# A change to a kernel

A Trainium2 kernel in Tile. Each change is traced through the code before it is run; then its result is given, and at the end why.

## The inputs

From the reference program:

~~~python
D_MODEL = 1024
BATCH = 1
SEQ = 256
DEPTH = 1
D_MIX = D_MODEL
D_LRU = D_MIX // 2
D_ATTN = D_MIX - D_LRU
N_LRU_BLOCKS = 8
LRU_BLOCK = D_LRU // N_LRU_BLOCKS
CONV_WIDTH = 4
LRU_C = 8.0
N_HEADS = 8
HEAD_DIM = D_ATTN // N_HEADS
MOBA_BLOCK = 256
MOBA_TOPK = 3
Q_CHUNK = 32
REL_BUCKETS = 32
REL_MAX_DIST = 128
N_GROUPS = 4
EXPERTS_PER_GROUP = 8
N_EXPERTS = N_GROUPS * EXPERTS_PER_GROUP
EXPERT_TOPK = 2
D_EXPERT = 256
MOE_ROWS = 128
LN_EPS = 1e-5
DEEPNORM_ALPHA = (2.0 * DEPTH) ** 0.25
DEEPNORM_BETA = (8.0 * DEPTH) ** -0.25
N_MOD = 6
D_IN_PROJ = 2 * D_LRU + 3 * D_ATTN
kernel_name = 'hymba_rglru_moba_hmoe_deepnorm_layer'
~~~

The reference program's inputs, by name, type and shape:

~~~text
x: float32 [1, 256, 1024]
c: float32 [1, 1024]
w_ada: float32 [1, 1024, 6144]
b_ada: float32 [1, 6144]
w_in: float32 [1, 1024, 2560]
conv_w: float32 [1, 4, 512]
conv_b: float32 [1, 512]
w_gate_a: float32 [1, 8, 64, 64]
b_gate_a: float32 [1, 8, 64]
w_gate_x: float32 [1, 8, 64, 64]
b_gate_x: float32 [1, 8, 64]
lru_lambda: float32 [1, 512]
rel_bias: float32 [32, 8]
norm_lru_g: float32 [1, 512]
norm_attn_g: float32 [1, 512]
w_out: float32 [1, 1024, 1024]
ln1_g: float32 [1, 1024]
ln1_b: float32 [1, 1024]
w_router_group: float32 [1, 1024, 4]
b_router_group: float32 [1, 4]
w_router_expert: float32 [1, 1024, 32]
b_router_expert: float32 [1, 32]
w1: float32 [1, 32, 1024, 256]
w3: float32 [1, 32, 1024, 256]
w2: float32 [1, 32, 256, 1024]
ln2_g: float32 [1, 1024]
ln2_b: float32 [1, 1024]
~~~

## The kernel

This version passes the check below. Parts that the changes do not touch are left out, as marked.

~~~python
import math
from contextlib import ExitStack
import numpy as np
import concourse.bass as bass
import concourse.tile as tile
from concourse import mybir
from concourse._compat import with_exitstack
F32 = mybir.dt.float32
F32R = mybir.dt.float32r
BF = mybir.dt.bfloat16
I32 = mybir.dt.int32
U32 = mybir.dt.uint32
AF = mybir.ActivationFunctionType
OP = mybir.AluOpType
AX = mybir.AxisListType
PSUM = bass.MemoryType.PSUM
DRAM = bass.MemoryType.DRAM
S, D = 256, 1024
H, DH = 8, 64
NE, DE = 32, 256
KD = D // 128
EPS = 1e-5
ALPHA = 2.0 ** 0.25
LRU_C = 8.0
NEG = -1e30
NB = 32
MAXD = 128
NS, RS = 4, 9
U128, U64, U32N = 7, 8, 8
UA, UB, UC = 1, 1 + U128, 1 + U128 + U64
NU = 1 + U128 + U64 + U32N
class Pack:
    def __init__(self):
        self.cols, self.at, self.n = [], {}, 0
    def put(self, name, a):
        a = np.asarray(a)
        b = np.zeros((128, a.shape[1]), np.float32)
        b[:a.shape[0]] = a
        self.at[name] = (self.n, a.shape[1])
        self.n += a.shape[1]
        self.cols.append(b)
    def array(self):
        return np.ascontiguousarray(np.concatenate(self.cols, 1))
def buckets():
    rel = np.arange(384) - 127
    n = np.maximum(rel, 0)
    half = NB // 2
    big = half + np.floor(np.log(np.maximum(n, 1) / half) / math.log(MAXD / half) * half + 1e-9).astype(int)
    bucket = np.where(n < half, n, np.minimum(big, NB - 1))
    oh = np.zeros((NB + 1, 384))
    oh[bucket, np.arange(384)] = rel >= 0
    oh[NB] = rel < 0
    return oh
def shape_constants(k):
    p = np.arange(128)
    e = np.arange(NE)
    k.put("before", (p[:, None] < p[None, :]).astype(np.float32))
    k.put("e", np.tile(e, (128, 1)))
    k.put("grp", np.tile(e // 8, (128, 1)))
    k.put("seg", np.tile(np.concatenate([(e > 0)] * 3), (128, 1)))
    k.put("p", p[:, None])
    k.put("p2", 2 * p[:, None] + np.arange(2)[None, :])
def pack_inputs(i):
# ... lines 64 to 68 left out
    a.put("iota", np.tile(p, (128, 1)))
    a.put("slot", p[:, None] + 128 * np.arange(NU)[None, :])
    a.put("ubase", np.tile(128 * np.arange(NU), (128, 1)))
    prior = np.stack([i["b_router_expert"][0], np.repeat(i["b_router_group"][0], NE // 4)])
    a.put("prow", np.tile(prior.reshape(1, -1), (128, 1)))
# ... lines 74 to 94 left out
PAR = {"cw": 0, "cb": 16, "ba": 20, "bx": 24, "lam": 28, "gl": 32, "ga": 36}
def arrays_of(inputs):
    i = {k: np.asarray(v) for k, v in inputs.items()}
    a, b, wg, rb, ln = pack_inputs(i)
    r = {k: np.ascontiguousarray(i[k]) for k in ("x", "w_ada", "w_in", "w_out", "w1", "w3", "w2")}
    r["b_ada"] = np.ascontiguousarray(i["b_ada"].reshape(12, 512))
    r["pack_a"], r["pack_b"], r["w_gate"], r["rb"], r["ln"] = a.array(), b.array(), wg, rb, ln
    return r, a.at, b.at
@with_exitstack
def layer(ctx: ExitStack, tc: tile.TileContext, at_a, at_b, x, w_ada, b_ada, w_in, w_out, w1, w3, w2,
          pack_a, pack_b, w_gate, rb, ln, out, dbg=None):
    nc = tc.nc
    te, ve, se, ge, sy = nc.tensor, nc.vector, nc.scalar, nc.gpsimd, nc.sync
    dbg = dbg or {}
    def dump(name, ap):
        if name in dbg:
            sy.dma_start(dbg[name], ap)
    cst = ctx.enter_context(tc.tile_pool(name="cst", bufs=1))
    drm = ctx.enter_context(tc.tile_pool(name="drm", bufs=1, space=DRAM))
    ctx.enter_context(tc.manual_schedule())
    psc = ctx.enter_context(ExitStack())
    psa = psc.enter_context(tc.tile_pool(name="psa", bufs=1, space=PSUM, reuse_waits="tile"))
    psp = psc.enter_context(tc.tile_pool(name="psp", bufs=3, space=PSUM, reuse_waits="tile"))
    psx_ = ctx.enter_context(ExitStack())
    psx = psx_.enter_context(tc.tile_pool(name="psx", bufs=4, space=PSUM, side="right", reuse_waits="tile"))
    chain = ctx.enter_context(ExitStack())
    tmp = chain.enter_context(tc.tile_pool(name="tmp", bufs=2, side="right", reuse_waits="tile"))
    ch = chain.enter_context(tc.tile_pool(name="ch", bufs=1, side="right", reuse_waits="tile"))
    mox = ctx.enter_context(tc.tile_pool(name="mox", bufs=1))
    front = ctx.enter_context(ExitStack())
    misc = front.enter_context(tc.tile_pool(name="mis", bufs=1, reuse_waits="tile")).tile([128, 4096], F32, name="misc")
    early = ctx.enter_context(ExitStack())
    split_pool = early.enter_context(tc.tile_pool(name="spl", bufs=1, reuse_waits="tile"))
    ul = split_pool.tile([128, 2, KD, 256], F32R, name="ul")
    arena = cst.tile([128, 28672], F32, name="arena")
    X = arena[:, 20480:28672]
    def slot(i):
        return arena[:, i * 4096:(i + 1) * 4096]
    def t4(i):
        return X[:, 4096 + i * 1024:4096 + (i + 1) * 1024].rearrange("p (a b) -> p a b", a=4)
    turn = [0]
    def bank(pool=None):
        turn[0] += 1
        return (pool or (psx, psp)[turn[0] % 2]).tile([128, 512], F32, name="b")
    def abank():
        return psa.tile([128, 512], F32, name="a")
    xt = ch.tile([128, 2, D], F32, name="xt")
    pka = cst.tile([128, pack_a.shape[1]], F32, name="pka")
    pkb = ch.tile([128, pack_b.shape[1]], F32, name="pkb")
    wgt = misc[:, 0:1024]
    brows = misc[:, 2048:3072].rearrange("p (g n) -> p g n", g=2)
    def A(name):
        o, w = at_a[name]
        return pka[:, o:o + w]
    def K(name, rows=128):
        o, w = at_b[name]
        return pkb[:rows, o:o + w]
    def P(name, m, n=1):
        o = at_a["par"][0] + PAR[name] + m
        return pka[:, o:o + n]
# ... lines 155 to 157 left out
    def load(s, src):
        n, w = src.shape[1:]
        t = (slot(s) if isinstance(s, int) else s).rearrange("p (k n) -> p k n", k=n)
        for h in range(2):
            q = slice(h * n // 2, (h + 1) * n // 2)
            sy.dma_start(t[:, q], src[:, q])
        return t
    def load_vec(v, q, s):
        return load(s, ada[:, 4 * q:4 * q + 4, v * D:(v + 1) * D])
    def load_ada(g, q, s):
        return load(s, ada[:, 2 * q:2 * q + 2, g * 2048:(g + 1) * 2048])
    def load_win(j, s):
        return load(s, win[:, :, j * 512:(j + 1) * 512])
    def load_wo(j, s):
        return load(s, wov[:, 4 * j:4 * j + 4])
    se.dma_start(pka, pack_a)
    rbt = misc[:NB + 1, 3072:3464]
    sy.dma_start(xt[:, 0], x[0, 0:128])
    se.dma_start(rbt, rb)
    sy.dma_start(xt[:, 1], x[0, 128:256])
    AD, W = {}, {}
    V1 = {}
# ... lines 180 to 185 left out
    negh = cst.tile([128, 2], F32, name="negh")
    ve.memset(negh, -0.5)
    ones32 = ch.tile([128, 32], F32, name="ones32")
    ve.memset(ones32, 1.0)
    avg = ch.tile([128, 1], F32, name="avg")
    ve.memset(avg, 1.0 / (32 * 512))
    inv32 = ch.tile([128, 1], F32, name="inv32")
    ve.memset(inv32, 1.0 / 32)
    onesf = ch.tile([128, 128], F32, name="onesf")
    ge.memset(onesf, 1.0)
    oneb = ch.tile([128, 128], BF, name="oneb")
    ge.memset(oneb, 1.0)
    def rstd_of(dst, var):
        ve.tensor_scalar(dst, var, EPS, None, op0=OP.add)
        ge.tensor_tensor(dst, dst, negh[:, :dst.shape[1]], op=OP.pow)
    def stats(src):
        st = tmp.tile([128, 2, 6], F32, name="bst")
        mv = tmp.tile([128, 2], F32, name="bmv", bufs=4)
        rs = tmp.tile([128, 1], F32, name="brs", bufs=4)
        for h in range(2):
            ve.bn_stats(st[:, h], src[h] if isinstance(src, (list, tuple)) else src[:, h * 512:(h + 1) * 512])
        ve.bn_aggr(mv, st)
        rstd_of(rs, mv[:, 1:2])
        return mv, rs
    sil = ch.tile([128, KD], F32, name="sil")
    se.activation(sil, A("c"), AF.Tanh, scale=0.5)
    ve.tensor_scalar(sil, sil, 0.5, 0.5, op0=OP.mult, op1=OP.add)
    ve.tensor_mul(sil, sil, A("c"))
    cd = ch.tile([128, KD, 32], F32, name="cd")
    ve.tensor_copy(cd, sil[:, :, None].to_broadcast([128, KD, 32]))
    sel4 = ident[:, 0:128:32]
    pv = bank(psp)
    te.matmul(pv[:H, :384], rbt[:, 384:392], rbt[:, 0:384], start=True, stop=True)
    vr = misc[:H, 2048:2432]
    nx = ch.tile([128, 2, D], F32, name="nx")
    nxT = [bank(psx) for _ in range(4)]
    for i in range(2):
        mv, rs = stats(xt[:, i])
# ... lines 224 to 228 left out
    for b in range(4):
        q = slice(2 * b, 2 * b + 2)
        n = nxT[b].rearrange("p (k t) -> p k t", k=2)
        se.activation(ul[:, 0, q], n, AF.Copy)
        ve.tensor_copy(nT[:, q], n)
        ve.tensor_sub(ul[:, 1, q], n, ul[:, 0, q])
    ve.tensor_copy(vr, pv[:H, :384])
    vrd = drm.tile([H, 384], F32, name="vrd")
    se.dma_start(vrd, vr)
    T = X[:, 0:2048].rearrange("p (h j) -> p h j", h=H)
    hb = ch.tile([128, 8], F32, name="hb")
    ge.tensor_scalar(hb, P("ba", 0, 8), 0.5, None, op0=OP.mult)
    sp = ch.tile([128, 6, 4], F32, name="sp")
# ... lines 242 to 244 left out
    ve.tensor_tensor(a_, a_, lam, op=OP.max)
    se.activation(w_, a_, AF.Exp, scale=-1.0)
    ge.tensor_scalar(s_, w_, 2.0, None, op0=OP.add)
# ... lines 248 to 256 left out
    ge.tensor_scalar(acc_, acc_, 2.0, None, op0=OP.mult)
    ge.tensor_add(r_, r_, acc_)
    cs = ch.tile([128, 2, 4], F32, name="cs")
    ge.tensor_scalar(cs[:, 0], r_, -0.5 * LRU_C, None, op0=OP.mult)
    ge.tensor_scalar(cs[:, 1], r_, 0.5 * LRU_C, None, op0=OP.mult)
    def vec_cols(v):
        pa = abank()
        for k in range(KD):
            for j in range(4):
                te.matmul(pa[32 * j:32 * j + 32, 0:256], cd[:, k], V1[v, k // 4][:, k % 4, j * 256:(j + 1) * 256],
                          start=(k == 0), stop=(k == KD - 1), skip_group_check=True, tile_position=(0, 32 * j))
        r = tmp.tile([128, 256], F32, name="row", bufs=1)
        ve.tensor_copy(r, pa[:, 0:256])
        p = bank(psp if v else psx)
        for s in range(2):
            te.matmul(p[:, s:8:2], r[:, s * 128:(s + 1) * 128], sel4, start=True, stop=True)
        return p[:, 0:8]
    mod1 = ch.tile([128, 2, 8], F32, name="mod1")
# ... lines 275 to 277 left out
    def rows_of(w, scale=None):
        units.extend((w, k, scale) for k in range(KD))
    def ahead(n):
        while len(split) < min(n, len(units)):
            w, k, scale = units[len(split)]
            t = split_pool.tile([128, 2, 512], F32R, name="w", bufs=4)
            if scale is None:
                se.activation(t[:, 0], w[:, k], AF.Copy)
                ve.tensor_sub(t[:, 1], w[:, k], t[:, 0])
            else:
                se.activation(t[:, 0], w[:, k], AF.Copy, scale=scale[:, k:k + 1])
                ve.scalar_tensor_tensor(t[:, 1], w[:, k], scale[:, k:k + 1], t[:, 0], op0=OP.mult, op1=OP.subtract)
            split.append(t)
    def half(bs, m):
        return bs[m // 2][:, (m % 2) * 256:(m % 2) * 256 + 256]
    parts3 = ((0, 0), (0, 1), (1, 0))
    def proj_T(u, pool, after=None):
        bs = [bank(pool) for _ in range(2)]
        for k in range(KD):
            ahead(u + k + 4)
            t = split[u + k]
            for m in range(4):
                for a, b in parts3:
                    te.matmul(half(bs, m), t[:, a, m * 128:(m + 1) * 128], ul[:, b, k], start=(k + m % 2 + a + b == 0),
                              stop=(k == KD - 1 and a == 1), skip_group_check=True)
            if after:
                after(k)
        return bs
    rows_of(W["x"], mod1[:, 1])
    px = proj_T(0, psp)
    W["y"] = load_win(1, 0)
    sy.dma_start(pkb, pack_b)
    rows_of(W["y"])
    p = vec_cols(0)
    ahead(9)
    W["q"] = load_win(2, 3)
    sy.dma_start(wgt, w_gate)
    ge.memset(brows[:, 0], 0.0)
    sy.dma_start(brows[0:128:32, 0], b_ada[4:8])
    AD[1, 0] = load_ada(1, 0, 1)
    ve.tensor_add(mod1[:, 0], p, A("bcol")[:, 0:8])
    shd = misc[:, 3072:3328].rearrange("p (k n) -> p k n", k=KD)
    ve.tensor_copy(shd, mod1[:, 0, :, None].to_broadcast([128, KD, 32]))
    def u_part(k):
        se.activation(ul[:, 0, k], nT[:, k], AF.Identity, scale=mod1[:, 1, k:k + 1], bias=mod1[:, 0, k:k + 1])
        (ge if k % 2 else ve).tensor_scalar(nT[:, k], nT[:, k], mod1[:, 1, k:k + 1], mod1[:, 0, k:k + 1], op0=OP.mult,
                                            op1=OP.add)
        ve.tensor_sub(ul[:, 1, k], nT[:, k], ul[:, 0, k])
    u_part(0)
    u_part(1)
    pb = bank(psx)
    for k in range(KD):
        j = k % 4
        te.matmul(pb[32 * j:32 * j + 32], shd[:, k], W["x"][:, k], start=(k < 4), stop=(k >= 4), skip_group_check=True,
                  tile_position=(0, 32 * j))
    W["k"] = load_win(3, 2)
    sy.dma_start(T, bass.AP(tensor=vrd.tensor, offset=vrd.offset, ap=[[1, 128], [384, H], [1, 256]]))
    AD[1, 1] = load_ada(1, 1, 4)
    rowx = brows[:, 1]
    xb = ch.tile([128, 4], F32, name="xb")
    xl, xc = t4(0), t4(1)
    def shift(m):
        se.activation(xl[:, m], half(px, m), AF.Identity, bias=xb[:, m:m + 1])
    def conv(m):
        se.activation(xc[:, m], xl[:, m], AF.Identity, scale=P("cw", 12 + m), bias=P("cb", m))
        for j in range(1, 4):
            ve.scalar_tensor_tensor(xc[:, m, j:], xl[:, m, :S - j], P("cw", (3 - j) * 4 + m), xc[:, m, j:],
                                    op0=OP.mult, op1=OP.add)
    def after_y(k):
        if k < 6:
            u_part(k + 2)
        if k == 0:
            se.activation(rowx, pb, AF.Copy)
        elif k == 2:
            pb2 = bank(psp)
            for j in range(4):
                te.matmul(pb2[:, j:j + 1], rowx[:, j * 128:(j + 1) * 128], inv32, start=True, stop=True)
# ... lines 355 to 360 left out
    py = proj_T(8, psx, after_y)
# ... lines 362 to 365 left out
    trib = ch.tile([128, 128], BF, name="trib")
    ge.tensor_copy(trib, K("before"))
    prior = misc[:, 1792:1857]
    over = misc[:NE, 3456:3520].rearrange("p (a b) -> p a b", a=2)
    def compare_priors():
        row, col = prior[:, :NE], prior[:NE, 2 * NE:]
        ve.tensor_add(row, A("prow")[:, :NE], A("prow")[:, NE:])
        ve.tensor_add(col, A("pcol")[:NE, 0:1], A("pcol")[:NE, 1:2])
        ve.tensor_scalar(over[:, 0], row[:NE], col, None, op0=OP.is_lt)
        ve.scalar_tensor_tensor(over[:, 1], row[:NE], col, K("before")[:NE, :NE], op0=OP.is_equal, op1=OP.mult)
        ve.tensor_add(over[:, 0], over[:, 0], over[:, 1])
    def rank_priors():
        p = bank(psx)
        te.matmul(p[:, :NE], onesf[:NE], over[:, 0], start=True, stop=True)
        ve.tensor_copy(prior[:, NE:2 * NE], p[:, :NE])
    def early_experts():
        row, rank = prior[:, :NE], prior[:, NE:2 * NE]
        ve.tensor_scalar(stat, rank, RS - 0.5, 32.0, op0=OP.is_gt, op1=OP.mult)
        ve.scalar_tensor_tensor(stat, rank, RS + NS - 0.5, stat, op0=OP.is_lt, op1=OP.mult)
        ve.tensor_scalar(e32, rank, 32.0, -32.0 * RS, op0=OP.mult, op1=OP.add)
        eid = ch.tile([128, NS], F32, name="eid")
        for j in range(NS):
            ve.scalar_tensor_tensor(row, rank, float(RS + j), K("e"), op0=OP.is_equal, op1=OP.mult, accum_out=eid[:, j:j + 1])
        ve.tensor_scalar(eos, eid, 128.0, None, op0=OP.mult)
    stat = ch.tile([128, NE], F32, name="stat")
    e32 = ch.tile([128, NE], F32, name="e32")
    eos = ch.tile([128, NS], I32, name="eos")
    def ada_mm(g, q, pt):
        for k in range(2):
            for j in range(4):
                te.matmul(pt[32 * j:32 * j + 32], cd[:, 2 * q + k], AD[g, q][:, k, j * 512:(j + 1) * 512],
                          start=(q == 0 and k == 0), stop=(q == 3 and k == 1), skip_group_check=True, tile_position=(0, 32 * j))
    def ada_rows(pt):
        r = misc[:, 1024:1536]
        ve.tensor_add(r, pt, brows[:, 0])
        return r
    def vec_mm(v, q, pt):
        o = (v - 4) * 256
        for k in range(4):
            for j in range(4):
                te.matmul(pt[32 * j:32 * j + 32, o:o + 256], cd[:, 4 * q + k], V1[v, q][:, k, j * 256:(j + 1) * 256],
                          start=(q + k == 0), stop=(q == 1 and k == 3), skip_group_check=True, tile_position=(0, 32 * j))
    def vec_rows(v, pt):
        o = (v - 4) * 256
        r = misc[:, 1536:1792] if v == 4 else tmp.tile([128, 256], F32, name="row", bufs=1)
        ve.tensor_add(r, pt[:, o:o + 256], brows[:, 1, o:o + 256])
        return r
    wg = wgt.rearrange("p (m g j) -> p m g j", m=4, g=2)
    tha, thx = t4(2), t4(3)
    av, tv = t4(0), tha
    a2 = t4(1)
    hs = t4(1)
    def after_q(k):
        if k == 0:
            conv(3)
        elif k == 1:
            compare_priors()
        elif k == 3:
            pg = [[], []]
            for m in range(4):
                for g in range(2):
                    if m % 2 == 0:
                        pg[g].append(bank(psx))
                    te.matmul(half(pg[g], m), wg[:, m, g], xc[:, m], start=True, stop=True)
            for m in range(4):
                se.activation(tha[:, m], half(pg[0], m), AF.Tanh, scale=0.5, bias=hb[:, m:m + 1])
                se.activation(thx[:, m], half(pg[1], m), AF.Tanh, scale=0.5, bias=hb[:, 4 + m:5 + m])
        elif k == 5:
            exps(0)
# ... lines 435 to 441 left out
    def exps(m):
        se.activation(av[:, m], tha[:, m], AF.Exp, scale=cs[:, 0, m:m + 1], bias=cs[:, 0, m:m + 1])
    def tanhs(m):
        se.activation(tv[:, m], tha[:, m], AF.Tanh, scale=cs[:, 1, m:m + 1], bias=cs[:, 1, m:m + 1])
    def after_k(k):
        if k == 0:
            ve.tensor_mul(a2, av, av)
            tanhs(0)
        elif k == 1:
            tanhs(1)
            tanhs(2)
        elif k == 2:
            tanhs(3)
            ve.scalar_tensor_tensor(a2, a2, 1.0, tv, op0=OP.add, op1=OP.mult)
        elif k == 3:
            se.activation(a2, a2, AF.Sqrt, scale=0.25)
        elif k == 4:
            ve.tensor_mul(thx, thx, a2)
        elif k == 5:
            for m in range(4):
                ve.tensor_tensor_scan(hs[:, m], av[:, m], thx[:, m], 0.0, op0=OP.mult, op1=OP.add)
        elif k == 7:
            ve.tensor_mul(hs, hs, gy)
    qT = nx[:, 0].rearrange("p (m t) -> p m t", m=4)
    kT = nx[:, 1].rearrange("p (m t) -> p m t", m=4)
    pa1 = abank()
    ada_mm(1, 0, pa1)
    AD[1, 2] = load_ada(1, 2, 1)
    rows_of(W["k"])
    pq = proj_T(16, psp, after_q)
    AD[1, 3] = load_ada(1, 3, 3)
    qh = [qT[:, 2 * b:2 * b + 2].rearrange("p a b -> p (a b)") for b in range(2)]
    se.activation(qh[0], pq[0], AF.Copy, scale=DH ** -0.5)
    ve.tensor_scalar(qh[1], pq[1], DH ** -0.5, None, op0=OP.mult)
    ada_mm(1, 1, pa1)
    V1[4, 0] = load_vec(4, 0, 4)
    rows_of(W["v"])
    ge.memset(brows[:, 1], 0.0)
    sy.dma_start(brows[0:128:32, 1].rearrange("p (v n) -> p v n", v=2),
                 b_ada[8:12].rearrange("(v a) (h n) -> (a h) v n", v=2, h=2))
    pk = proj_T(24, psp, after_k)
    wo = [load_wo(0, 2)]
    ada_mm(1, 2, pa1)
    ada_mm(1, 3, pa1)
    wo.append(load_wo(1, 1))
    V1[4, 1] = load_vec(4, 1, 3)
    for b in range(2):
        se.activation(kT[:, 2 * b:2 * b + 2], pk[b].rearrange("p (a b) -> p a b", a=2)[:, :, ::-1], AF.Copy)
    rows1 = ada_rows(pa1)
    sqt = t4(0)
    AT = {}
    def heads(i, b):
        return [4 * (b // 2) + b % 2 + 2 * c for c in range(2)] if i else [b + 2 * c for c in range(4)]
    def scores(i, b, pool=None):
        n, w = (2, 256) if i else (4, 128)
        p = bank(pool)
        q3 = p.rearrange("p (a b) -> p a b", a=n)
        hh = heads(i, b)
        for c, h in enumerate(hh):
            m, r = h // 2, (h % 2) * 64
            te.matmul(q3[:, c], qT[r:r + 64, m, i * 128:(i + 1) * 128], kT[r:r + 64, m, 256 - w:256], start=True, stop=True)
        s = tmp.tile([128, 512], F32, name="s")
        z = tmp.tile([128, 12], F32, name="z")
        s3 = s.rearrange("p (a b) -> p a b", a=n)
        AT[i, b] = s3, z
        ve.tensor_tensor(s3, q3, T[:, hh[0]:hh[-1] + 1:2, 0:w], op=OP.add)
        ve.tensor_reduce(z[:, 0:n], s3, axis=AX.X, op=OP.max, negate=True)
        for c in range(n):
            se.activation(s3[:, c], s3[:, c], AF.Exp, bias=z[:, c:c + 1], accum_out=z[:, 4 + c:5 + c])
    turns = [0]
    def norm(i, b):
        s3, z = AT[i, b]
        n, w = s3.shape[1:]
        ve.reciprocal(z[:, 8:8 + n], z[:, 4:4 + n])
        at = turns[0] % 2 * 512
        turns[0] += 1
        sn = misc[:, at:at + 512].rearrange("p (a b) -> p a b", a=n)
        ve.tensor_tensor(sn, s3[:, :, ::-1], z[:, 8:8 + n, None].to_broadcast([128, n, w]), op=OP.mult)
        AT[i, b] = sn, at
    def pt(i, b):
        sn, at = AT[i, b]
        n, w = sn.shape[1:]
        p = bank()
        for c in range(n):
            for j in range(w // 128):
                o = (j * n + c) * 128
                te.transpose(p[:, o:o + 128], sn[:, c, j * 128:(j + 1) * 128], ident)
        t = misc[:, 3072 + at:3584 + at]
        se.activation(t, p, AF.Copy)
        AT[i, b] = t
    def pv_mm(i, g):
        n = 2 if i else 4
        p = bank()
        for c in range(n):
            for j in range(4 // n):
                for s in range(2):
                    h = heads(i, 2 * g + s)[c]
                    te.matmul(p[s * 64:s * 64 + 64, c * 128:c * 128 + 128], V[:, j, h * 64:(h + 1) * 64],
                              AT[i, 2 * g + s][:, (j * n + c) * 128:(j * n + c) * 128 + 128], start=(j == 0),
                              stop=(j == 4 // n - 1), skip_group_check=True, tile_position=(0, 64 * s))
        m0, o = 2 * g, i * 128
        q = p[:, 0:n * 128].rearrange("p (m t) -> p m t", m=n)
        se.activation(sqa[:, m0:m0 + n, o:o + 128], q, AF.Square)
        for m in range(n):
            ve.tensor_scalar(mT[:, 4 + m0 + m, o:o + 128], q[:, m], P("ga", m0 + m), None, op0=OP.mult)
    V = X[:, 2048:3072].rearrange("p (i d) -> p i d", i=2)
    sqa = t4(3)
    pvv = [bank(psp) for _ in range(2)]
    def v_part(k):
        ahead(32 + k + 4)
        t = split[32 + k]
        for i in range(2):
            for wa, ua in parts3:
                te.matmul(pvv[i], ul[:, ua, k, i * 128:(i + 1) * 128], t[:, wa], start=(k + wa + ua == 0),
                          stop=(k == KD - 1 and wa == 1))
    def rms_rows(sq, pool=None):
        w = sq.shape[2]
        p = bank(pool)
        for m in range(4):
            te.matmul(p[32 * m:32 * m + 32, :w], ones32, sq[:, m], start=True, stop=True, skip_group_check=True,
                      tile_position=(0, 32 * m))
        row = tmp.tile([128, 256], F32, name="row", bufs=1)[:, :w]
        se.activation(row, p[:, :w], AF.Copy)
        return row
    def rms_cols(row, r, pool=None):
        n = r.shape[1]
        p2 = bank(pool)
        for i in range(n):
            te.matmul(p2[:, i:i + 1], row[:, i * 128:(i + 1) * 128], avg, start=True, stop=True)
        rstd_of(r, p2[:, :n])
    def wo_mm(i, h, part, pool=None):
        p = bank(pool)
        for m in range(4):
            k = 4 * part + m
            te.matmul(p, mT[:, k, i * 128:(i + 1) * 128], wo[k // 4][:, k % 4, h * 512:(h + 1) * 512],
                      start=(m == 0), stop=(m == 3))
        return p
    def base(i, h):
        p = wo_mm(i, h, 0)
        sl = slice(h * 512, (h + 1) * 512)
        ve.scalar_tensor_tensor(xt[:, i, sl], p, rl[:, i:i + 1], xt[:, i, sl], op0=OP.mult, op1=OP.add)
    mod2p = mox.tile([128, 2, 8], F32, name="mod2p")
    def mod2_cols(o, rows, lo, n):
        p = bank(psp)
        w = 128 // n
        for h in range(n):
            for k in range(KD):
                te.matmul(p[w * h:w * h + w, k:k + 1], rows[:, k::KD], sel4[:, lo + h:lo + h + 1],
                          start=True, stop=True, skip_group_check=True, tile_position=(0, w * h))
        se.activation(mod2p[:, o], p[:, 0:8], AF.Copy, bias=float(o))
    g1b = X[:, 3072:4096]
    for h in range(2):
        ge.partition_broadcast(g1b[:, h * 512:(h + 1) * 512], rows1[32 * h:32 * h + 1])
    for k in range(4):
        ge.tensor_mul(wo[0][:, k], wo[0][:, k], g1b)
    rl = ch.tile([128, 2], F32, name="rl")
    ra = ch.tile([128, 2], F32, name="ra")
    v_part(0)
    mod2_cols(0, rows1, 2, 2)
    se.activation(sqt, hs, AF.Square)
    v_part(1)
    scores(0, 0, psx)
    v_part(2)
    v_part(3)
    row = rms_rows(sqt, psx)
    ahead(40)
    scores(0, 1, psx)
    norm(0, 0)
    v_part(4)
    V1[5, 0] = load_vec(5, 0, 0)
    rms_cols(row, rl, psx)
    for k in range(5, KD):
        v_part(k)
    for i in range(2):
        se.activation(V[:, i], pvv[i], AF.Copy)
    early.close()
    late = ctx.enter_context(tc.tile_pool(name="lat", bufs=1, reuse_waits="tile"))
    last = late.tile([128, 4096], F32, name="last")
    V1[5, 1] = load_vec(5, 1, last)
    merge = ctx.enter_context(ExitStack())
    merge_pool = merge.enter_context(tc.tile_pool(name="mrg", bufs=1, reuse_waits="tile"))
    mT = merge_pool.tile([128, 8, 256], F32, name="mT")
    lnb = merge_pool.tile([128, 2, D], F32, name="lnb")
    for k in range(4):
        ge.tensor_mul(wo[1][:, k], wo[1][:, k], g1b)
    for i in range(2):
        se.activation(xt[:, i], xt[:, i], AF.Copy, scale=ALPHA)
    for m in range(4):
        ve.tensor_scalar(mT[:, m], hs[:, m], P("gl", m), None, op0=OP.mult)
    lnr = t4(2).rearrange("p a b -> p (a b)")
    sy.dma_start(lnr[0:33:32], ln[0:2])
    pa2 = abank()
    ex = {"w1": w1[0].rearrange("e (p k) f -> (e p) (k f)", k=KD), "w3": w3[0].rearrange("e (p k) f -> (e p) (k f)", k=KD),
          "w2": w2[0].rearrange("e (p k) f -> (e p) (k f)", k=2)}
    srows = []
    def load_static(e, part):
        if not srows:
            srows.extend(nc.values_load(eos[0:1, j:j + 1], engines=[mybir.EngineType.SP], min_val=0, max_val=(NE - 1) * 128)
                         for j in range(NS))
        src = ex[("w1", "w3", "w2")[part]][bass.ds(srows[e], 128)]
        sy.dma_start(place[e][1] if part == 2 else place[e][0][:, part * 2048:(part + 1) * 2048], src)
    w2_at = [arena[:, o:o + 2048] for o in (8192, 10240, 4096, 6144, 24576, 26624)]
    place = [(slot(4), w2_at[0]), (slot(3), w2_at[1]), (slot(0), w2_at[2]), (last, w2_at[3])]
    def statics(*parts):
        for e, part in parts:
            load_static(e, part)
# ... lines 648 to 650 left out
    lg = ch.tile([128, 2, 40], F32, name="lg")
    ve.memset(lg, NEG)
    crow = ch.tile([128, 144], F32, name="crow")
    aid = ch.tile([128, 128], F32, name="aid")
    ve.tensor_scalar(aid, ident, ALPHA, None, op0=OP.mult)
    def bn(i, src):
        st = tmp.tile([128, 2, 6], F32, name="bst")
        mv = tmp.tile([128, 2], F32, name="bmv", bufs=4)
        for h in range(2):
            ve.bn_stats(st[:, h], src[:, h * 512:(h + 1) * 512])
        return st, mv
    def bn_end(st, mv):
        rs = tmp.tile([128, 1], F32, name="brs", bufs=4)
        ve.bn_aggr(mv, st)
        rstd_of(rs, mv[:, 1:2])
        return mv, rs
    def z_of(i, bs):
        st = tmp.tile([128, 2, 6], F32, name="bst")
        mv = tmp.tile([128, 2], F32, name="bmv", bufs=4)
        for h in range(2):
            sl = slice(h * 512, (h + 1) * 512)
            ve.scalar_tensor_tensor(xt[:, i, sl], bs[h], ra[:, i:i + 1], xt[:, i, sl], op0=OP.mult, op1=OP.add)
            ve.bn_stats(st[:, h], xt[:, i, sl])
        return bn_end(st, mv)
    def x2_of(i, mv, rs):
        for h in range(2):
            sl = slice(h * 512, (h + 1) * 512)
            ve.scalar_tensor_tensor(xt[:, i, sl], xt[:, i, sl], mv[:, 0:1], lnb[:, 0, sl], op0=OP.subtract, op1=OP.mult)
        for h in range(2):
            sl = slice(h * 512, (h + 1) * 512)
            ve.scalar_tensor_tensor(xt[:, i, sl], xt[:, i, sl], rs, lnb[:, 1, sl], op0=OP.mult, op1=OP.add)
    def raw_T(i):
        zT = t4(3 * i).rearrange("p a b -> p (a b)").rearrange("p (k t) -> p k t", k=KD)
        for b in range(2):
            p = bank(psp)
            for k in range(4):
                te.transpose(p[:, k * 128:(k + 1) * 128], xt[:, i, 4 * b + k::KD], ident)
            se.activation(zT[:, 4 * b:4 * b + 4], p.rearrange("p (a t) -> p a t", a=4), AF.Copy)
        return zT
    def raw_mm(i, zT):
        p = bank(psp)
        for k in range(KD):
            te.matmul(p[:, 0:36], zT[:, k], wsh[:, k, 0:36], start=(k == 0), stop=(k == KD - 1))
        return p
    def raw_end(i, p, st):
        mv, rs = st
        t = tmp.tile([128, 36], F32, name="lgr")
        ve.scalar_tensor_tensor(t, crow[:, 0:36], mv[:, 0:1], p[:, :36], op0=OP.mult, op1=OP.add)
        ve.scalar_tensor_tensor(t, t, rs, crow[:, 72:108], op0=OP.mult, op1=OP.add)
        return t
    def logits(i, t, st):
        mv, rs = st
        ve.scalar_tensor_tensor(t, crow[:, 36:72], mv[:, 0:1], t, op0=OP.mult, op1=OP.add)
        ve.scalar_tensor_tensor(lg[:, i, 0:36], t, rs, crow[:, 108:144], op0=OP.mult, op1=OP.add)
    def cols_of(v):
        return v[:, :, None].to_broadcast([128, KD, 36])
    wsd = ch.tile([128, KD, 36], F32, name="wsd")
    wsum = ch.tile([128, 144], F32, name="wsum")
    def constants():
        ve.tensor_tensor(wsh[:, :, 36:72], wr, cols_of(mod2p[:, 1]), op=OP.mult)
        ve.tensor_tensor(wsh[:, :, 0:36], wsh[:, :, 36:72], cols_of(A("lcol")[:, 0:8]), op=OP.mult)
        ve.tensor_tensor(wsh[:, :, 72:108], wsh[:, :, 36:72], cols_of(A("lcol")[:, 8:16]), op=OP.mult)
        ve.tensor_reduce(wsum[:, 0:108], wsh.rearrange("p k e -> p e k"), axis=AX.X, op=OP.add)
    def constants_mm():
        p = abank()
        te.matmul(p[:, 0:108], onesf, wsum[:, 0:108], start=True, stop=True)
        se.activation(crow[:, 0:72], p[:, 0:72], AF.Copy, scale=-1.0)
        se.activation(crow[:, 72:108], p[:, 72:108], AF.Copy)
    def constants_shift():
        ve.tensor_tensor(wsd, wr, cols_of(mod2p[:, 0]), op=OP.mult)
        ve.tensor_reduce(wsum[:, 108:144], wsd.rearrange("p k e -> p e k"), axis=AX.X, op=OP.add)
    def constants_shift_mm():
        p = bank(psp)
        te.matmul(p[:, 0:36], onesf, wsum[:, 108:144], start=True, stop=False)
        te.matmul(p[:, 0:36], onesf[0:1], K("br", 1), start=False, stop=True)
        se.activation(crow[:, 108:144], p[:, 0:36], AF.Copy)
    norm(0, 1)
    pt(0, 0)
    early_experts()
    vec_mm(4, 0, pa2)
    statics((0, 0), (0, 1))
    pt(0, 1)
    scores(1, 0)
    constants_shift()
    pv_mm(0, 0)
    scores(1, 1)
    norm(1, 0)
    base(0, 0)
    row = rms_rows(sqa[:, :, 0:128])
    vec_mm(4, 1, pa2)
    statics((1, 0), (1, 1))
    pt(1, 0)
    rms_cols(row, ra[:, 0:1])
    norm(1, 1)
    base(0, 1)
    pt(1, 1)
    scores(1, 2, psp)
    bs = [wo_mm(0, h, 1, psx) for h in range(2)]
    lnst = [z_of(0, bs)]
    norm(1, 2)
    scores(1, 3, psp)
    vec_mm(5, 0, pa2)
    statics((2, 0), (2, 1))
    pv_mm(1, 0)
    pt(1, 2)
    norm(1, 3)
    rows2 = vec_rows(4, pa2)
    for i in range(2):
        ge.partition_broadcast(lnb[:, i], lnr[32 * i:32 * i + 1])
    base(1, 0)
    zT0 = raw_T(0)
    x2_of(0, *lnst[0])
    pt(1, 3)
    vec_mm(5, 1, pa2)
    statics((3, 0), (3, 1))
    mod2_cols(1, rows2, 0, 4)
    constants_shift_mm()
    pv_mm(1, 1)
    base(1, 1)
    statics((0, 2), (1, 2))
    constants()
    row = rms_rows(sqa[:, :, 128:256], psp)
    bs = [wo_mm(1, 0, 1, psx)]
    rms_cols(row, ra[:, 1:2], psp)
    st0 = bn_end(*bn(0, x2[:, 0]))
    rows3 = vec_rows(5, pa2)
    bs.append(wo_mm(1, 1, 1, psx))
    statics((2, 2), (3, 2))
    constants_mm()
    pl0 = raw_mm(0, zT0)
    lnst.append(z_of(1, bs))
    place += [(misc, w2_at[4]), (X[:, 0:4096], w2_at[5])]
    nmr = ch.tile([128, 2], F32, name="nmr")
    def parts(i, mv, rs):
        ge.tensor_scalar(nmr[:, i:i + 1], mv[:, 0:1], rs, -1.0, op0=OP.mult, op1=OP.mult)
        se.activation(n2[:, i], x2[:, i], AF.Identity, scale=rs, bias=nmr[:, i:i + 1])
        se.activation(nhl[:, 0, i], n2[:, i], AF.Copy)
    def low_part(i):
        ge.tensor_sub(nhl[:, 1, i], n2[:, i], nhl[:, 0, i])
    psx_.close()
    accp = ctx.enter_context(tc.tile_pool(name="accp", bufs=1, space=PSUM, side="right", reuse_waits="tile"))
    acc = [[accp.tile([128, 512], F32, name=f"acc{i}{h}") for h in range(2)] for i in range(2)]
    def acc_init(i, h):
        te.matmul(acc[i][h], aid, x2[:, i, h * 512:(h + 1) * 512], start=True, stop=False, skip_group_check=True)
    g2b = mox.tile([128, D], F32, name="g2b")
    for j in range(4):
        ge.partition_broadcast(g2b[:, j * 256:(j + 1) * 256], rows3[32 * j:32 * j + 1])
    zT1 = raw_T(1)
    t0 = raw_end(0, pl0, lnst[0])
    logits(0, t0, st0)
    pl1 = raw_mm(1, zT1)
    x2_of(1, *lnst[1])
    st1 = bn(1, x2[:, 1])
    t1 = raw_end(1, pl1, lnst[1])
    merge.close()
    nhl = ctx.enter_context(tc.tile_pool(name="nhp", bufs=1, reuse_waits="tile")).tile([128, 2, 2, D], F32R, name="nhl")
    st1 = bn_end(*st1)
    parts(0, *st0)
    parts(1, *st1)
    low_part(0)
    low_part(1)
    sm = ch.tile([128, 2, 8], F32, name="sm")
    em = ch.tile([128, 2, 8], F32, name="em")
    gi = ch.tile([128, 2, 8], U32, name="gi")
    ei = ch.tile([128, 2, 8], U32, name="ei")
    mk = ch.tile([128, 2, NE], F32, name="mk")
    om = ch.tile([128, 2, 2, NE], F32, name="om")
    mb = ch.tile([128, 2, NE], BF, name="mb")
    def top(i):
        ve.max(sm[:, i], lg[:, i, NE:40])
        ve.max_index(gi[:, i], sm[:, i], lg[:, i, NE:40])
        ve.tensor_scalar(mk[:, i], K("grp"), gi[:, i, 0:1], NEG, op0=OP.not_equal, op1=OP.mult)
        ve.tensor_add(mk[:, i], mk[:, i], lg[:, i, :NE])
        ve.max(em[:, i], mk[:, i])
        ve.max_index(ei[:, i], em[:, i], mk[:, i])
        for k in range(2):
            ve.tensor_scalar(om[:, k, i], K("e"), ei[:, i, k:k + 1], None, op0=OP.is_equal)
        ve.tensor_add(mb[:, i], om[:, 0, i], om[:, 1, i])
# ... lines 829 to 831 left out
    dump("lg", lg)
    p = bank(psp)
    te.matmul(p[:, 64:96], oneb, mb[:, 0], start=True, stop=False)
    te.matmul(p[:, 64:96], oneb, mb[:, 1], start=False, stop=True)
# ... lines 836 to 838 left out
    ns = ch.tile([128, NE], F32, name="ns")
    r = ch.tile([128, NE], F32, name="r")
    blk = ch.tile([128, 3, NE], F32, name="blk")
    inc = ch.tile([128, 3, NE], F32, name="inc")
    ve.tensor_sub(ns, p[:, 64:96], stat)
    ve.tensor_scalar(r, ns, 192.0, None, op0=OP.is_gt)
# ... lines 845 to 850 left out
    un = ch.tile([128, 2], F32, name="un")
# ... lines 852 to 859 left out
    eidc = ch.tile([128, 4], F32, name="eidc")
    jnk = ch.tile([128, NE], F32, name="jnk")
# ... lines 862 to 864 left out
    gw = ch.tile([128, 2, 2], F32, name="gw")
    gt = ch.tile([128, 2, 8], F32, name="gt")
    gs = ch.tile([128, 4, 2], F32, name="gs")
    ve.tensor_scalar(gs[:, 0], sm[:, :, 0], -1.0, None, op0=OP.mult)
    ve.tensor_sub(gs[:, 2], em[:, :, 1], em[:, :, 0])
    for i in range(2):
        se.activation(gt[:, i], lg[:, i, NE:40], AF.Exp, bias=gs[:, 0, i:i + 1], accum_out=gs[:, 1, i:i + 1])
    se.activation(gs[:, 2], gs[:, 2], AF.Exp)
    warm = ch.tile([128, 1], F32, name="warm")
    se.activation(warm, ones32[:, 0:1], AF.Silu)
    nui = mox.tile([128, 4], I32, name="nui")
    ve.tensor_copy(nui[:, 0:3], inc[:, :, NE - 1])
    ve.tensor_copy(nui[:, 3:4], un[:, 1:2])
    p2 = bank(psp)
    for a in range(3):
        te.transpose(p2[:, a * 128:(a + 1) * 128], eidc[:, a:a + 1].to_broadcast([128, 128]), ident)
    rk = ch.tile([128, 2, NE], F32, name="rk")
    ve.tensor_copy(rk, p[:, 0:64].rearrange("p (i e) -> p i e", i=2))
    exc = ch.tile([128, 3, NE], F32, name="exc")
    pl = ch.tile([128, 6, NE], F32, name="pl")
# ... lines 885 to 887 left out
    eoi = mox.tile([128, 3, 40], I32, name="eoi")
    ve.tensor_scalar(eoi, p2[:, :384].rearrange("p (a b) -> p a b", a=3)[:, :, :40], 128.0, K("p"), op0=OP.mult,
                     op1=OP.add)
    eo2 = mox.tile([128, 2, 40], I32, name="eo2")
    w2r = w2[0].rearrange("e f d -> (e f) d")
    pool_n, sync_n = {}, {}
    def count(a, m):
        for to, eng in ((pool_n, mybir.EngineType.Pool), (sync_n, mybir.EngineType.SP)):
            to[a] = nc.values_load(nui[0:1, a:a + 1], engines=[eng], min_val=0, max_val=m)
    def fetch(a, ks, at, what="132", sync=False, have=False):
        n = sync_n if sync else pool_n
        def one(k, to, name):
            if sync:
                row = nc.values_load(eoi[0:1, a, k:k + 1], engines=[mybir.EngineType.SP], min_val=0, max_val=(NE - 1) * 128)
                sy.dma_start(to, ex[name][bass.ds(row, 128)])
            else:
                at = eoi[:, a, k:k + 1] if name in ex else eo2[:, name, k:k + 1]
                ge.indirect_dma_start(out=to, out_offset=None, in_=ex.get(name, w2r),
                                      in_offset=bass.IndirectOffsetOnAxis(ap=at, axis=0),
                                      bounds_check=NE * (128 if name in ex else 256) - 1, oob_is_err=False)
        for part, name, lo in (("13", "w1", 0), ("13", "w3", 2048), ("2", "w2", 0), ("h", "w2", 0), ("h", "w2", 1024)):
            if part in what:
                for k, i in zip(ks, at):
                    to = place[i][part != "13"][:, lo:lo + (1024 if part == "h" else 2048)]
                    name = lo // 1024 if part == "h" else name
                    if a == 2 and k < 4:
                        with tc.If(n[3] < k + 1) as c:
# ... lines 915 to 937 left out
    for i in range(2):
        for h in range(2):
            acc_init(i, h)
    p_ = bank(psp)
    for k in range(2):
        for i in range(2):
            j = 2 * k + i
            te.transpose(p_[:, j * 128:(j + 1) * 128], gw[:, k, i:i + 1].to_broadcast([128, 128]), ident)
    ve.scalar_tensor_tensor(base_a, exc[:, 0], 128.0, stat, op0=OP.mult, op1=OP.subtract)
    ve.tensor_scalar(q1, exc[:, 1], 64.0, float(128 * UB), op0=OP.mult, op1=OP.add)
    ve.tensor_scalar(base_b, exc[:, 2], 32.0, float(128 * UC), op0=OP.mult, op1=OP.add)
    ve.tensor_scalar(base_a, base_a, float(128 * UA), None, op0=OP.add)
    ve.tensor_mul(q1, q1, blk[:, 1])
    ve.tensor_mul(base_b, base_b, blk[:, 2])
# ... lines 952 to 955 left out
    s2 = ch.tile([128, 2, NE], F32, name="s2")
    cmp_ = ch.tile([128, 2, 2, NE], F32, name="cmp")
    def bc(a):
        return a[:, None, :].to_broadcast([128, 2, NE])
# ... lines 960 to 966 left out
    sl4 = ch.tile([128, 2, 2], F32, name="sl4")
    for k in range(2):
        ve.tensor_mul(om[:, k], om[:, k], s2)
    ve.tensor_reduce(sl4, om, axis=AX.X, op=OP.add)
    sla = mox.tile([128, NU, 4], F32, name="sla")
# ... lines 972 to 976 left out
    oh = mox.tile([128, 2, 256], F32R, name="oh")
    def gather(us, x):
# ... lines 979 to 984 left out
        def run():
            for b in range(4):
# ... lines 987 to 992 left out
                for k in (2 * b, 2 * b + 1):
                    q = p[:, (k % 2) * 256:(k % 2) * 256 + n]
                    sc, sh = mod2p[:, 1, k:k + 1], mod2p[:, 0, k:k + 1]
                    if k % 2:
                        se.activation(xg[x][:, k, :n], q, AF.Identity, scale=sc, bias=sh)
                    else:
                        ve.tensor_scalar(xg[x][:, k, :n], q, sc, sh, op0=OP.mult, op1=OP.add)
        return run
    first = gather([0, UA], 0)
    p = bank(psp)
    for k in range(2):
        for i in range(2):
# ... lines 1005 to 1007 left out
    mo = ctx.enter_context(tc.tile_pool(name="mo", bufs=1, side="right", reuse_waits="tile"))
    xg = [mo.tile([128, KD, 256], F32, name="xg0")]
    srow = mo.tile([128, 512], F32, name="srow")
    wrow = mo.tile([128, 512], F32, name="wrow")
    se.activation(srow, p, AF.Copy)
    se.activation(wrow, p_, AF.Copy)
    psc.close()
    lnr = mo.tile([128, 512], F32, name="lnr")
    for i in range(2):
        sy.dma_start(lnr[64 * i:64 * i + 33:32], ln[2 + i:3 + i].rearrange("a (h n) -> (a h) n", h=2))
    pms = [ctx.enter_context(tc.tile_pool(name=f"pm{b}", bufs=1, space=PSUM, reuse_waits="tile")) for b in range(4)]
    ring = [0, 1, 2, 3]
    xg.append(mo.tile([128, KD, 256], F32, name="xg1"))
    kept = [None]
    def mbank():
        b = next(b for b in ring if b != kept[0])
        ring.remove(b)
        ring.append(b)
        return pms[b].tile([128, 512], F32, name="m")
    G = mo.tile([128, 256], F32R, name="G")
    yh = mo.tile([128, D], F32R, name="yh")
    yl = mo.tile([128, D], F32R, name="yl")
    hh = mo.tile([128, 256], F32, name="hh")
    hT = mo.tile([128, 2, 128], F32, name="hT")
    def combine(h):
        sl = slice(h * 512, (h + 1) * 512)
        for y in (yh, yl):
            for i in range(2):
                te.matmul(acc[i][h], G[:, i * 128:(i + 1) * 128], y[:, sl], start=False, stop=False, skip_group_check=True)
    def unit(u, ng, at, x, c, then=None, before=True):
        w = 128 // ng
        xs = xg[x][:, :, c * 128:(c + 1) * 128]
        col = A("slot")[:, u:u + 1]
        junk = mo.tile([128, 512], F32, name="ys", bufs=2)
        ws = mo.tile([128, 1], F32, name="ws", bufs=2)
        ve.scalar_tensor_tensor(junk, srow, col, wrow, op0=OP.is_equal, op1=OP.mult, accum_out=ws)
        run = gather(*then) if then else None
        ph = mbank()
        for a in range(2):
            for k in range(KD):
                for g in range(ng):
                    te.matmul(ph[g * w:(g + 1) * w, a * 256:(a + 1) * 256], xs[:, k, g * w:(g + 1) * w],
                              place[at[g]][0].rearrange("p (a k f) -> p a k f", a=2, k=KD)[:, a, k], start=(k == 0),
                              stop=(k == KD - 1), skip_group_check=True, tile_position=(0, g * w))
        se.activation(hh, ph[:, 0:256], AF.Silu)
        ve.tensor_mul(hh, hh, ph[:, 256:512])
# ... lines 1054 to 1058 left out
        for j in range(2):
            te.transpose(p[:, j * 128:(j + 1) * 128], hh[:, j::2], ident)
        se.activation(hT.rearrange("p a b -> p (a b)"), p[:, :256], AF.Copy)
        if before:
            combine(1)
# ... lines 1064 to 1066 left out
        for j, h in ((0, 0), (0, 1), (1, 0), (1, 1)) if ng == 4 else ((0, 0), (1, 0), (0, 1), (1, 1)):
            for g in range(ng):
                te.matmul(ps[h][g * w:(g + 1) * w], hT[:, j, g * w:(g + 1) * w],
                          place[at[g]][1][:, j * 1024 + h * 512:j * 1024 + (h + 1) * 512], start=(j == 0), stop=(j == 1),
                          skip_group_check=True, tile_position=(0, g * w))
        for h, p in enumerate(ps):
            ys = mo.tile([128, 512], F32, name="ys", bufs=2)
            q = 512 >> h
            for o in range(0, 512, q):
                sl = slice(h * 512 + o, h * 512 + o + q)
                ve.scalar_tensor_tensor(ys[:, o:o + q], p[:, o:o + q], ws, g2b[:, sl], op0=OP.mult, op1=OP.mult)
                se.activation(yh[:, sl], ys[:, o:o + q], AF.Copy)
            for o in range(0, 512, q):
                sl = slice(h * 512 + o, h * 512 + o + q)
                ve.tensor_sub(yl[:, sl], ys[:, o:o + q], yh[:, sl])
    n128, n64, n32 = [nc.values_load(nui[0:1, i:i + 1], min_val=0, max_val=m) for i, m in ((0, U128), (1, 2 * U64), (2, NE))]
    def region(n, step, j, end, one, final=None):
        if j < end:
            with tc.If(n > step * j) as c:
                one(j)
                region(n, step, j + 1, end, one, final)
            if final:
                with c.Else():
                    final()
        elif final:
            final()
    def keep():
        kept[0] = ring[0]
    def use():
        ring.remove(kept[0])
        ring.insert(0, kept[0])
        kept[0] = None
    first()
    def once(a, n, f):
        with tc.If(sync_n[a] < n):
            f()
    def first_of_b():
        fetch(1, [5], [5], "132", True)
    def first_of_c(at, what="132", sync=True):
        fetch(2, at, at, what, sync)
# ... lines 1107 to 1109 left out
    fetch(1, [2, 3], [2, 3])
    once(1, 3, lambda: first_of_c([2, 3]))
    unit(UA, 1, [4], 0, 1, ([UA + 1, UA + 2], 0))
    fetch(1, [4], [4])
    def one128(j):
        if j > 1:
            fetch(0, [j], [5], "132", True)
        then = ([v for v in (UA + j + 1, UA + j + 2) if v < UB], 0) if j % 2 == 0 and j + 1 < U128 else None
        unit(UA + j, 1, [5], 0, 1 - j % 2, then)
        once(0, j + 2, first_of_b)
    keep()
    region(n128, 1, 1, U128, one128)
    use()
    once(1, 5, lambda: first_of_c([4, 5]))
    unit(UB, 2, [0, 1], 1, 0, ([UB + 2, UC], 0))
    first_of_c([0, 1], sync=False)
    def one64(j):
        if j > 2:
            fetch(1, [2 * j, 2 * j + 1], [4, 5], "132", True)
        then = ([v for v in (UB + j + 1, UB + j + 2) if v < UC], 1) if j % 2 == 0 and j + 1 < U64 else None
        x, c = {1: (1, 1), 2: (0, 0)}.get(j, (1, 1 - j % 2))
        unit(UB + j, 2, [2, 3] if j == 1 else [4, 5], x, c, then)
        if j == 1:
            first_of_c([2, 3], sync=False)
        else:
            once(1, 2 * j + 3, lambda: first_of_c([4, 5]))
    keep()
    region(n64, 2, 1, U64, one64)
    use()
    lnb2 = xg[1].rearrange("p k t -> p (k t)").rearrange("p (i d) -> p i d", i=2)
    for j in range(4):
        ge.partition_broadcast(lnb2[:, j // 2, j % 2 * 512:j % 2 * 512 + 512], lnr[32 * j:32 * j + 1])
    def pos(k):
        return [q % 6 for q in k]
# ... lines 1144 to 1157 left out
    one32(0)
    region(n32, 4, 1, U32N, one32, lambda: [combine(h) for h in range(2)])
    ot = arena[:, 2 * D:4 * D].rearrange("p (i d) -> p i d", i=2)
    tmp = mo
    ms = [stats([acc[i][0], acc[i][1]]) for i in range(2)]
    nm = mo.tile([128, 1], F32, name="nm")
    ge.tensor_scalar(nm, ms[1][0][:, 0:1], ms[1][1], -1.0, op0=OP.mult, op1=OP.mult)
    for i, h in ((1, 1), (0, 0), (0, 1), (1, 0)):
# ... lines 1166 to 1168 left out
        if i + h == 2:
            se.activation(o, acc[i][h], AF.Identity, scale=rs, bias=nm)
            ge.tensor_mul(o, o, lnb2[:, 0, sl])
            ge.tensor_add(o, o, lnb2[:, 1, sl])
        else:
            ve.scalar_tensor_tensor(o, acc[i][h], mv[:, 0:1], lnb2[:, 0, sl], op0=OP.subtract, op1=OP.mult)
            ve.scalar_tensor_tensor(o, o, rs, lnb2[:, 1, sl], op0=OP.mult, op1=OP.add)
            sy.dma_start(out[0, i * 128:(i + 1) * 128, sl], o)
    sy.dma_start(out[0, 128:256, 512:D], ot[:, 1, 512:D])
def kernel(**inputs):
    import concourse.bacc as bacc
    from concourse.bass_utils import run_bass_kernel_spmd
    nc = bacc.Bacc("TRN2", target_bir_lowering=False, num_devices=1)
    arrays, at_a, at_b = arrays_of(inputs)
    args = {n: nc.dram_tensor(f"in_{n}", a.shape, mybir.dt.from_np(a.dtype), kind="ExternalInput").ap()
            for n, a in arrays.items()}
    o = nc.dram_tensor("out", (1, S, D), F32, kind="ExternalOutput").ap()
    with tile.TileContext(nc) as tc:
        layer(tc, at_a, at_b, out=o, **args)
    r = run_bass_kernel_spmd(nc, [{f"in_{n}": a for n, a in arrays.items()}], core_ids=[0])
    return r.results[0]["out"]
~~~

## The check

Each version is built for the chip and then run in the instruction-level simulator with its race detector on. The run must end, and the outputs must be finite and agree with the reference within bounds. A version can fail by a data race, a semaphore race, a deadlock, NaN or inf, wrong values, a read of memory that it has not written, or a refusal by the build. The simulator fills memory that was never written with NaN and refuses most reads of bytes that still belong to an earlier tile. Tile gives a tile its slot at its first write; tiles of one tag take their slots in the order in which the code first writes them, while other ready work may be reordered; a deadlock over slots is found when the kernel is built.

## Change 1, to the kernel above

~~~diff
--- before.py
+++ after.py
@@ -408,7 +408,7 @@
     def vec_rows(v, pt):
         o = (v - 4) * 256
         r = misc[:, 1536:1792] if v == 4 else tmp.tile([128, 256], F32, name="row", bufs=1)
-        ve.tensor_add(r, pt[:, o:o + 256], brows[:, 1, o:o + 256])
+        ve.scalar_tensor_tensor(r, pt[:, o:o + 256], 5.0 - v, brows[:, 1, o:o + 256], op0=OP.add, op1=OP.add)
         return r
     wg = wgt.rearrange("p (m g j) -> p m g j", m=4, g=2)
     tha, thx = t4(2), t4(3)
@@ -462,6 +462,10 @@
                 ve.tensor_tensor_scan(hs[:, m], av[:, m], thx[:, m], 0.0, op0=OP.mult, op1=OP.add)
         elif k == 7:
             ve.tensor_mul(hs, hs, gy)
+    def mod2_cols(o, rows):
+        t = drm.tile(list(rows.shape), F32, name=f"mod2d{o}")
+        sy.dma_start(t, rows)
+        return lambda e: e.dma_start(mod2p[:, o], t.rearrange("a n -> (a n)").rearrange("(p k) -> p k", k=KD))
     qT = nx[:, 0].rearrange("p (m t) -> p m t", m=4)
     kT = nx[:, 1].rearrange("p (m t) -> p m t", m=4)
     pa1 = abank()
@@ -488,6 +492,8 @@
     for b in range(2):
         se.activation(kT[:, 2 * b:2 * b + 2], pk[b].rearrange("p (a b) -> p a b", a=2)[:, :, ::-1], AF.Copy)
     rows1 = ada_rows(pa1)
+    mod2p = mox.tile([128, 2, 8], F32, name="mod2p")
+    mod2_cols(0, rows1[64:128:32])(sy)
     sqt = t4(0)
     AT = {}
     def heads(i, b):
@@ -580,15 +586,6 @@
         p = wo_mm(i, h, 0)
         sl = slice(h * 512, (h + 1) * 512)
         ve.scalar_tensor_tensor(xt[:, i, sl], p, rl[:, i:i + 1], xt[:, i, sl], op0=OP.mult, op1=OP.add)
-    mod2p = mox.tile([128, 2, 8], F32, name="mod2p")
-    def mod2_cols(o, rows, lo, n):
-        p = bank(psp)
-        w = 128 // n
-        for h in range(n):
-            for k in range(KD):
-                te.matmul(p[w * h:w * h + w, k:k + 1], rows[:, k::KD], sel4[:, lo + h:lo + h + 1],
-                          start=True, stop=True, skip_group_check=True, tile_position=(0, w * h))
-        se.activation(mod2p[:, o], p[:, 0:8], AF.Copy, bias=float(o))
     g1b = X[:, 3072:4096]
     for h in range(2):
         ge.partition_broadcast(g1b[:, h * 512:(h + 1) * 512], rows1[32 * h:32 * h + 1])
@@ -597,7 +594,6 @@
     rl = ch.tile([128, 2], F32, name="rl")
     ra = ch.tile([128, 2], F32, name="ra")
     v_part(0)
-    mod2_cols(0, rows1, 2, 2)
     se.activation(sqt, hs, AF.Square)
     v_part(1)
     scores(0, 0, psx)
@@ -712,7 +708,7 @@
         ve.tensor_tensor(wsh[:, :, 72:108], wsh[:, :, 36:72], cols_of(A("lcol")[:, 8:16]), op=OP.mult)
         ve.tensor_reduce(wsum[:, 0:108], wsh.rearrange("p k e -> p e k"), axis=AX.X, op=OP.add)
     def constants_mm():
-        p = abank()
+        p = bank(psp)
         te.matmul(p[:, 0:108], onesf, wsum[:, 0:108], start=True, stop=True)
         se.activation(crow[:, 0:72], p[:, 0:72], AF.Copy, scale=-1.0)
         se.activation(crow[:, 72:108], p[:, 72:108], AF.Copy)
@@ -731,13 +727,14 @@
     statics((0, 0), (0, 1))
     pt(0, 1)
     scores(1, 0)
-    constants_shift()
     pv_mm(0, 0)
     scores(1, 1)
     norm(1, 0)
     base(0, 0)
     row = rms_rows(sqa[:, :, 0:128])
     vec_mm(4, 1, pa2)
+    rows2 = vec_rows(4, pa2)
+    read2 = mod2_cols(1, rows2[0:128:32])
     statics((1, 0), (1, 1))
     pt(1, 0)
     rms_cols(row, ra[:, 0:1])
@@ -751,19 +748,17 @@
     scores(1, 3, psp)
     vec_mm(5, 0, pa2)
     statics((2, 0), (2, 1))
+    read2(sy)
     pv_mm(1, 0)
     pt(1, 2)
     norm(1, 3)
-    rows2 = vec_rows(4, pa2)
+    constants_shift()
     for i in range(2):
         ge.partition_broadcast(lnb[:, i], lnr[32 * i:32 * i + 1])
     base(1, 0)
     zT0 = raw_T(0)
     x2_of(0, *lnst[0])
     pt(1, 3)
-    vec_mm(5, 1, pa2)
-    statics((3, 0), (3, 1))
-    mod2_cols(1, rows2, 0, 4)
     constants_shift_mm()
     pv_mm(1, 1)
     base(1, 1)
@@ -773,7 +768,6 @@
     bs = [wo_mm(1, 0, 1, psx)]
     rms_cols(row, ra[:, 1:2], psp)
     st0 = bn_end(*bn(0, x2[:, 0]))
-    rows3 = vec_rows(5, pa2)
     bs.append(wo_mm(1, 1, 1, psx))
     statics((2, 2), (3, 2))
     constants_mm()
@@ -792,18 +786,21 @@
     acc = [[accp.tile([128, 512], F32, name=f"acc{i}{h}") for h in range(2)] for i in range(2)]
     def acc_init(i, h):
         te.matmul(acc[i][h], aid, x2[:, i, h * 512:(h + 1) * 512], start=True, stop=False, skip_group_check=True)
-    g2b = mox.tile([128, D], F32, name="g2b")
-    for j in range(4):
-        ge.partition_broadcast(g2b[:, j * 256:(j + 1) * 256], rows3[32 * j:32 * j + 1])
     zT1 = raw_T(1)
     t0 = raw_end(0, pl0, lnst[0])
     logits(0, t0, st0)
     pl1 = raw_mm(1, zT1)
+    vec_mm(5, 1, pa2)
+    statics((3, 0), (3, 1))
+    rows3 = vec_rows(5, pa2)
     x2_of(1, *lnst[1])
     st1 = bn(1, x2[:, 1])
     t1 = raw_end(1, pl1, lnst[1])
     merge.close()
     nhl = ctx.enter_context(tc.tile_pool(name="nhp", bufs=1, reuse_waits="tile")).tile([128, 2, 2, D], F32R, name="nhl")
+    g2b = mox.tile([128, D], F32, name="g2b")
+    for j in range(4):
+        ge.partition_broadcast(g2b[:, j * 256:(j + 1) * 256], rows3[32 * j:32 * j + 1])
     st1 = bn_end(*st1)
     parts(0, *st0)
     parts(1, *st1)
~~~

### Trace

1. The hunks, in order:
   - `vec_rows`: the add becomes `scalar_tensor_tensor` with immediate `5.0 - v`. It touches `pa2`, `brows[:, 1]`, and `misc[:, 1536:1792]` or the tag `row`.
   - A new `mod2_cols(o, rows)`: a DRAM tile `mod2d{o}`, a DMA into it, and a lambda that DMAs it to `mod2p[:, o]`.
   - `mod2p` is created after `rows1`, and column set 0 is filled on `sy`.
   - The old PE-based `mod2_cols` and its two calls go, with two `bank(psp)` calls.
   - `constants_mm` takes `bank(psp)` instead of `abank()`.
   - `rows2` moves up behind `vec_mm(4, 1)`, and `read2(sy)` comes after the (2,0),(2,1) statics.
   - `constants_shift` moves down. `vec_mm(5, 1)`, statics (3,0),(3,1), `rows3` and the `g2b` broadcasts move down too.

2. Is the new vector instruction legal and equal in value? `in0` is `pt[:, o:o+256]` in PSUM, the other tensor is SBUF and the scalar is an immediate. The Trainium skill's PSUM page allows a VectorE instruction one PSUM tensor input, and there is one. For v=4 the immediate is 1.0; for v=5 it is 0.0. The removed activation had `bias=float(o)`: 0 for shift, 1 for scale. `rows2` feeds only column set 1, so its 1.0 arrives once. `rows1` gets none, and `rows3` stays the plain sum.

3. Does the DRAM route give the old layout for o=0? The old code gave partition 64h+j, column k the value `rows1[32*(2+h), 8j+k]`. The new source `rows1[64:128:32]` is partitions 64 and 96, shape [2, 512]. Flat index 512h+8j+k equals 8(64h+j)+k, and `(p k) -> p k` with k=8 puts it at partition 64h+j, column k. First element: partition 0, k=0 gets row 64, column 0. Middle: partition 64, k=0 gets row 96, column 0. Last: partition 127, k=7 gets row 96, column 511. All equal.

4. And for o=1? `rows2[0:128:32]` is [4, 256]. The old partition 32h+j took `rows2[32h, 8j+k]`; flat 256h+8j+k is 8(32h+j)+k. Partition 127, k=7 gives row 96, column 255. Equal. The bias rows are in `brows` at partitions 0, 32, 64, 96, exactly those read. The partition stepping is in dim 0 of the DMA pattern, and the DRAM side is contiguous.

5. Could the read-back overtake the write, both being on `sy`? The DMA page of the Trainium skill says one queue does not order two DMAs; a completion wait is needed. `mod2d0` and `mod2d1` are separate pool tiles, and the read names the same tile `t` through `rearrange`. Tile records the RAW dependence and emits the wait. No raw AP bypasses the tile object. The two writes of `mod2p` are to `[:, 0]` and `[:, 1]`, disjoint, and readers follow both in program order.

6. Names: `mod2p` is a closure variable assigned before the first lambda call. `read2` is bound before `read2(sy)`. `constants_shift` reads `mod2p[:, 0]`, filled long before; `constants` reads `mod2p[:, 1]`, after `read2(sy)`. `constants_shift()` still precedes `constants_shift_mm()`.

7. Are the sources alive? `rows1` is `misc[:, 1024:1536]` and `rows2` is `misc[:, 1536:1792]`. `norm` writes columns 0 to 1023, `pt` writes 3072 to 4095, `prior` begins at 1792. `brows[:, 1]` is 2560 to 3071; `rows3` now reads it later. Printed writers between the old and new place include `raw_T` into `t4(3)`, `logits`, `raw_end`, `z_of`, `constants_mm` and the statics; none touches misc. Lines 648 to 650, which define `wsh`, are left out, but `constants()` preceded `rows3` before as well.

8. Bank `pa2` now lives longer. Writers: `vec_mm(4, 0)`, `(4, 1)`, then `(5, 0)` with start at q+k=0, then `(5, 1)` with start False. The (5,0) start clears the bits of the bank, but the v=4 sum is complete and `rows2` reads data, which is not cleared. Between (5,0) and (5,1), does anything else start in that bank? `psa` has bufs=1, and the only printed `abank()` there was `constants_mm`, which now uses `psp`. So the v=5 bits survive and q=1 accumulates. The VectorE read of columns 0:256 and the following PE write of 256:512 share a bank; Tile serializes such a pair.

9. Does `constants_mm` crowd `psp` (3 slots)? It takes one, read by two activations. `pl0` takes the next, `raw_T(1)` two more, one being the slot that `constants_mm` left. `raw_end(0, ...)` frees `pl0`, then `pl1` is taken. At most three are live: no cycle.

10. `bank()` chooses by `turn[0] % 2`, so removing the first old call flips the parity of unpooled calls (among them `pt`, `scores(1,0)`, `pv_mm`, `base`). Does that starve a pool? `pvv` holds two of `psp`, but its activations precede the first unpooled call. Each unpooled bank is consumed inside its own function. `bs` holds at most two of four `psx` banks. After `psx_.close()` every printed call names `psp`, so parity cannot reach a closed pool.

11. Overwrites by statics: (3,0),(3,1) write `last`, which holds `V1[5, 1]`; they still follow `vec_mm(5, 1)`. (1,0),(1,1) write slot 3, `V1[4, 1]`, after `vec_mm(4, 1)`. (2,0),(2,1) write slot 0 after `vec_mm(5, 0)`. (2,2),(3,2) cover slot 1 after the last `wo_mm`. All WAR pairs stay in program order.

12. Queue cycle on `sy`? The `mod2d1` write waits for `rows2`, which waits for `vec_mm(4, 1)`, whose load was issued earlier. `V1[5, 0]` and `V1[5, 1]` are also issued earlier. Every wait points backward in code order.

13. The tag `row` (bufs=1): the last `rms_rows` tile is read by `rms_cols` before `rows3` is written. `g2b` broadcasts read `rows3`, with no printed `row` allocation after it. `g2b` is in `mox`, unchanged in size; `nhl` takes the freed `mrg` space, 16 KiB for 16 KiB.

14. Weighing: no step ends in a fault. The riskiest new access is the same-queue read of `mod2d{o}`, closed by `sy.dma_start(t, rows)` and the lambda naming one tracked tile. The next is the longer accumulation in `pa2`, closed by `p = bank(psp)` in `constants_mm`. The forecast is a pass.

Verdict before the run: it passes the check (chance of passing: 88 in 100).

### Result

The version passed the check.

## Why change 1 passed

A near version deadlocked:

~~~text
DeadlockException: Deadlock detected!
Tile a_1472 (needed by I-1473, InstMatmult from kernel.py::712) is waiting for a slot of tag 'a' (without tag= or offset=, a tile's tag is its name) of pool 'psa' (bufs=1); all of that tag's slots are held by a_1121.
If the tiles on a line above must be live at the same time, raise bufs= for their tag or give some of them another tag.
  line 1183, in kernel: with tile.TileContext(nc) as tc:
~~~

From that version to this one:

~~~diff
--- before.py
+++ after.py
@@ -709,5 +709,5 @@
         ve.tensor_reduce(wsum[:, 0:108], wsh.rearrange("p k e -> p e k"), axis=AX.X, op=OP.add)
     def constants_mm():
-        p = abank()
+        p = bank(psp)
         te.matmul(p[:, 0:108], onesf, wsum[:, 0:108], start=True, stop=True)
         se.activation(crow[:, 0:72], p[:, 0:72], AF.Copy, scale=-1.0)
~~~

The most fragile place is the single slot of `psa` (`bufs=1`). The change moves `vec_mm(5, 1, pa2)` and `rows3 = vec_rows(5, pa2)` behind `constants_mm()`. `pa2` is therefore still live when the matmul in `constants_mm` needs its bank. `p = bank(psp)` gives that matmul another pool.

The near version kept `p = abank()`. Its message says that `a_1472`, needed by an `InstMatmult`, waits for a slot of tag `'a'` of pool `'psa'`, and that `a_1121` holds it. Both tiles have tag `a`. The message places the matmul at line 712, which by the hunk above is the `te.matmul` of `constants_mm`, so `a_1472` is its tile. `pa2` is the last `abank()` tile before it, so `a_1121` is `pa2`. The slot is freed only after the last access of `pa2`, the read in `rows3`. That read needs `vec_mm(5, 1)`, a PE instruction coded after the blocked matmul, and `tc.manual_schedule()` keeps PE in the written order, so the wait cannot end. The rule, one live tile per slot, comes from the message and from `bufs=1`.

In the kernel before the change, `rows3` stood ahead of `constants_mm()`, so the slot was free and `abank()` was harmless there.

In `psp`, the `constants_mm` tile is finished by its two activations, all coded before `raw_T(1)` needs a further slot.

The trace in hindsight. Steps 8 and 9 decide the case, but step 8 gives the new bank the wrong job: it credits it with "the v=5 bits survive". With one slot in `psa`, a second `abank()` tile could not clear those bits while `pa2` is live; it would wait for ever, as the near version did. Step 9 checks `psp` for a cycle, yet no step asks what `psa` would have done. Step 14 ranks the DRAM read-back as riskiest, and no near failure points there. Step 7 assumes that the left-out lines 648 to 650 define `wsh`. The pass settles, for the simulator, the doubts on read-back order, slot parity and the reuse of `row`; on a chip, not run.

To carry over. When a tile's last uses move later past another allocation from the same pool and tag, count the live tiles against `bufs`, and ask whether the releasing instruction is coded after the one that waits on an in-order engine.
